# A change to a kernel

A Trainium2 kernel in Tile. Each change is traced through the code before it is run; then its result is given, and at the end why.

## The inputs

From the reference program:

~~~python
D_MODEL = 1024
BATCH = 1
SEQ = 256
DEPTH = 2
D_MIX = D_MODEL
HEAD_DIM = 64
A_HEADS = 4
A_WIDTH = A_HEADS * HEAD_DIM
A_CHUNK = 128
B_HEADS = 8
B_DK = 64
B_DV = 64
B_WIDTH = B_HEADS * B_DV
B_CONV = 4
B_CHUNK = 64
C_HEADS = 4
C_DK = 32
C_DV = 64
C_KEY = C_HEADS * C_DK
C_WIDTH = C_HEADS * C_DV
C_RANK = 16
C_TAU = 16.0
C_CHUNK = 64
D_FF = 2816
ALPHA = (2.0 * DEPTH) ** 0.25
BETA_INIT = (8.0 * DEPTH) ** -0.25
EPS = 1e-5
SPLITS = (A_WIDTH, A_WIDTH,
          3 * B_WIDTH, B_WIDTH, B_HEADS, B_HEADS,
          C_KEY, C_KEY, C_WIDTH, C_WIDTH, C_RANK)
D_IN = sum(SPLITS)
DEPTH_2 = 1
MIX_WIDTH = D_MODEL
A_WIDTH_2 = MIX_WIDTH // 2
B_WIDTH_2 = MIX_WIDTH - A_WIDTH_2
A_HEADS_2 = A_WIDTH_2 // HEAD_DIM
B_HEADS_2 = B_WIDTH_2 // (2 * HEAD_DIM)
DIL_PATTERNS = ((128, 1), (512, 4), (2048, 16))
BAND_BLOCK = 128
Q_BLOCK = 128
N_EXPERTS = 32
TOP_K = 4
D_FF_2 = D_MODEL
SWIGLU_LIMIT = 7.0
SWIGLU_ALPHA = 1.702
MOE_BLOCK = 128
RMS_EPS = 1e-6
def setup_inputs(seed=0):
    out = dict(first_inputs(seed))
    for name, value in second_inputs(seed + 1).items():
        if name != "x":
            out[name + "_2"] = value
    return out
def setup_inputs(seed=0):
    import zlib
    import numpy as np
    out = dict(_drawn_inputs(seed))
    spreads = {}
    factors = {'sgu_ln_g': 5.6,
     'sgu_ln_b': 8.0,
     'gla_gate_up': 2.705,
     'gla_gate_b': 5.015,
     'gla_norm_g': 2.787,
     'norm1_g_2': 3.433,
     'a_q_norm_g_2': 8.0,
     'a_k_norm_g_2': 8.0,
     'b_q_norm_g_2': 6.852,
     'b_k_norm_g_2': 6.672,
     'lambda_q1_2': 62.232,
     'lambda_k1_2': 200.0,
     'lambda_q2_2': 3.185,
     'diff_norm_g_2': 4.298,
     'b_router_2': 17.279,
     'b_gate_up_2': 38.856,
     'b_down_2': 48.944,
     'norm2_g_2': 2.814}
    for name, (base, spread) in spreads.items():
        noise = np.random.default_rng([zlib.crc32(name.encode()), seed]).standard_normal(out[name].shape)
        drawn = base * np.exp(spread * noise) if base else spread * noise
        out[name] = jnp.asarray(drawn.astype(out[name].dtype))
    for name, factor in factors.items():
        out[name] = (out[name] * factor).astype(out[name].dtype)
    return out
~~~

## The kernel

This version passes the check below. Parts that the changes do not touch are left out, as marked.

~~~python
import itertools
import math
from contextlib import ExitStack
import concourse.bass as bass
import concourse.tile as tile
from concourse import mybir
from concourse._compat import with_exitstack
F32 = mybir.dt.float32
F32R = mybir.dt.float32r
AF = mybir.ActivationFunctionType
OP = mybir.AluOpType
AX = mybir.AxisListType
PSUM = bass.MemoryType.PSUM
P = 128
D = 1024
KD = D // P
# ... lines 17 to 21 left out
def drain(steps):
    for _ in steps:
# ... lines 24 to 26 left out
class Kernel:
# ... lines 28 to 45 left out
    def n(self, s):
        self.uid += 1
        return f"{s}_{self.uid}"
# ... lines 49 to 52 left out
    def consts(self):
# ... lines 54 to 57 left out
        self.xT = self.xp.tile([P, KD, 2 * T], F32R, tag="xT", name="xT")
# ... lines 59 to 81 left out
        self.after = c.tile([P, P], F32, name="after")
        nc.vector.scalar_tensor_tensor(self.after, io, 0.0, self.same, op0=OP.is_lt, op1=OP.mult)
# ... lines 84 to 125 left out
    def up_block(self, w, ab, h, l):
        nc = self.nc
        for k in range(KD):
            nc.tensor.matmul(w[:, ab], h[:, k], self.xT[:, k], start=(k == 0), stop=False)
            nc.tensor.matmul(w[:, ab, :T], l[:, k], self.xT[:, k, :T], start=False, stop=(k == KD - 1))
    def conv_block(self, w, h, l):
        mm = self.nc.tensor.matmul
        for k in range(KD):
# ... lines 134 to 136 left out
            mm(w, l[:, k], xh, start=False, stop=(k == KD - 1))
    def up_block_t(self, w, ab, h, l, t):
        half = lambda x: x.rearrange("p (s i) -> p s i", s=2)[:, :, t * P : (t + 1) * P]
        for k in range(KD):
            self.nc.tensor.matmul(half(w[:, ab]), h[:, k], half(self.xT[:, k]), start=(k == 0), stop=False)
            self.nc.tensor.matmul(half(w[:, ab]), l[:, k], half(self.xT[:, k]), start=False, stop=(k == KD - 1))
# ... lines 143 to 175 left out
    def to_T(self, src, t, ks=range(KD), psum=None):
# ... lines 177 to 189 left out
    def residual(self, acc, t, scale):
        for q in range(2):
            x = self.xn[t][:, q * 512 : (q + 1) * 512]
            self.nc.vector.scalar_tensor_tensor(acc[q], x, scale, acc[q], op0=OP.mult, op1=OP.add)
    def add_norm(self, pool, t, acc, eps, g, b, y):
        nc = self.nc
        st = pool.tile([P, 2, 6], F32, tag="ln_s", name=self.n("st"), bufs=2)
        for h in range(2):
            nc.vector.bn_stats(st[:, h], acc[h])
# ... lines 199 to 202 left out
        for h, s in enumerate(hs):
            nc.vector.scalar_tensor_tensor(y[:, s], acc[h], mv[:, 0:1], g[:, s], op0=OP.subtract, op1=OP.mult)
# ... lines 205 to 215 left out
    def ffn(self, w1, w3, w2, ln_g, ln_b, defer=2, extra=2, ahead=None, then=None, hook={}, after=None):
# ... lines 217 to 220 left out
        with self.tc.tile_pool(name=self.n("ffn"), bufs=2, reuse_waits="tile") as pool:
            acc = [[self.bank() for _ in range(2)] for _ in range(2)]
# ... lines 223 to 245 left out
            def products(gT, j, t, q, h, l, first, stop):
                gh = gT[:, j, t * P : (t + 1) * P]
                gl = gT[:, j, T + t * P : T + (t + 1) * P]
                mm = lambda g, w, start, stop: nc.tensor.matmul(acc[t][q], g, w[:, 0, q * 512 : (q + 1) * 512], start=start, stop=stop, skip_group_check=True)
# ... lines 250 to 252 left out
            def down(c, gT):
# ... lines 254 to 256 left out
                for j in range(2):
                    h, l = self.split(r[:, j : j + 1], pools=pools if c >= NCH - extra else None)
                    if late:
                        kept.append((gT, j, h, l))
                    for t in range(1 if late else 2):
                        for q in range(2):
                            products(gT, j, t, q, h, l, c == 0 and j == 0, (c in (0, NCH - 1)) and j == 1)
                        if c == 0 and j == 1:
                            self.residual(acc[t], t, 2.0 * ALPHA)
            def norm(t):
                self.add_norm(pool, t, acc[t], 4e-5, g_row, b_row, pool.tile([P, D], F32, tag="ln_y", name=self.n("y"), bufs=1))
            kept, prev = [], None
            for c in range(NCH):
# ... lines 270 to 273 left out
                hook.get(c, lambda: None)()
# ... lines 275 to 303 left out
    def natural(self, srcs, n, parts=None):
        w, hl = self.wide(), list(parts or ())
        def products(ks, t):
            for k in ks:
# ... lines 308 to 312 left out
                self.nc.tensor.matmul(w[:, t, :n], xl, h, start=False, stop=(k == KD - 1))
        if parts:
            for t in range(2):
                products(range(KD), t)
# ... lines 317 to 351 left out
    def mixing(self, l, ahead, after):
        nc, a, tc = self.nc, self.a, self.tc
        cols = lambda c0, c1: a["w_in"][l][:, c0:c1]
        with tc.tile_pool(name=self.n("mix"), bufs=1, reuse_waits="tile") as mp, tc.tile_pool(name=self.n("md"), bufs=1, space=bass.MemoryType.DRAM) as dp:
# ... lines 356 to 377 left out
            next(gla)
            zs = [mp.tile([P, 512], F32, name=f"zs{t}") for t in range(2)]
            sgu = self.sgu(cols)
            def gates():
# ... lines 382 to 385 left out
                yield
            acc = []
            def out(ks):
                acc.extend(self.wide() for _ in range(2))
                for k0 in ks:
                    for t in range(2):
                        self.to_T(self.mix[t], t, range(k0, k0 + 2))
                    yield from self.out_gemm(acc, a["w_out"][l], self.xT, (k0,), k0 == ks[0], False, ALPHA)
            fill = itertools.chain(gla, sgu, gates(), out((0, 6)))
            rest = lambda: next(fill, None)
# ... lines 396 to 406 left out
            def products(ks, t, qs):
                for k in ks:
                    xh, xl = (self.xT[:, k, at + t * P : at + (t + 1) * P] for at in (0, T))
                    for q in qs:
                        h, lo = (x[:, 0, q * 512 : (q + 1) * 512] for x in hl[k - 2])
                        for x, w, stop in ((xh, h, False), (xh, lo, False), (xl, h, k == 5)):
                            nc.tensor.matmul(acc[t][:, q], x, w, start=False, stop=stop, skip_group_check=True)
            def norm(t):
                self.add_norm(mp, t, [acc[t][:, 0], acc[t][:, 1]], 1e-5, g_row, b_row, self.b4("y"))
# ... lines 416 to 437 left out
    def out_gemm(self, acc, w, xT, ks, first, last, scale=None, gain=None):
        nc = self.nc
        for k0 in ks:
# ... lines 441 to 443 left out
            for j in range(2):
# ... lines 445 to 448 left out
                for t in range(2):
                    xh = xT[:, k, t * P : (t + 1) * P]
                    xl = xT[:, k, T + t * P : T + (t + 1) * P]
                    mm = lambda q, x, w, start, stop: nc.tensor.matmul(acc[t][:, q], x, w[:, 0, q * 512 : (q + 1) * 512], start=start, stop=stop, skip_group_check=True)
# ... lines 453 to 456 left out
                    if closed:
                        self.residual([acc[t][:, 0], acc[t][:, 1]], t, scale)
                self.beside()
                yield
# ... lines 461 to 473 left out
    def sgu(self, cols):
# ... lines 475 to 478 left out
        for t in range(2):
# ... lines 480 to 489 left out
            uvs.append(uv)
        yield
        for t in range(2):
# ... lines 493 to 500 left out
            yield
# ... lines 502 to 510 left out
    def gla(self, n1, vr):
# ... lines 512 to 550 left out
        yield
# ... lines 552 to 564 left out
        yield
        S = [None] * 4
        for n in range(3):
            t, c = n // 2, n % 2
            r = slice(c * 64, c * 64 + 64)
            b = self.bank()
            nc.tensor.matmul(b[:, :256], kdec[r, t], vr[t][r, 0:256], start=True, stop=True)
            S[n + 1] = mp.tile([P, 256], F32, tag="gS", name=self.n("gS"), bufs=3)
            nc.vector.tensor_tensor(S[n + 1].rearrange("p (h i) -> p h i", h=4), b[:, :256].rearrange("p (h i) -> p h i", h=4),
                                    hd[:, :, None].to_broadcast([P, 4, 64]), op=OP.mult)
            if n:
                nc.vector.scalar_tensor_tensor(S[n + 1], S[n], eb[:, n * 64 + 63 : n * 64 + 64], S[n + 1], op0=OP.mult, op1=OP.add)
        yield
        for t in range(2):
            b = self.bank()
            for c in range(2):
                n = 2 * t + c
                r = slice(c * 64, c * 64 + 64)
                if n:
                    nc.tensor.matmul(b[r, :256], qd[:, n * 64 : n * 64 + 64], S[n], start=True, stop=False, skip_group_check=True)
                for h in range(4):
                    nc.tensor.matmul(b[r, h * 64 : h * 64 + 64], pT[r, t * 256 + h * 64 : t * 256 + h * 64 + 64], vr[t][r, h * 64 : h * 64 + 64],
                                     start=(n == 0 and h == 0), stop=True, skip_group_check=True)
            o = self.b2("go")[:, :256]
            nc.scalar.activation(o, b[:, :256], AF.Copy)
            self.gate_out(o, vr[t][:, 256:512], 4, self.mix[t][:, 768:1024])
            yield
    def conv(self, cols, b0, eng=None):
        nc, mp = self.nc, self.mp
        cw = lambda k, blk: self.pcol[:, k * 12 + blk : k * 12 + blk + 1]
        eng = eng or nc.vector
        o = self.b4("cv").rearrange("p (b i) -> p b i", b=4)
        for half in range(2):
            blk = b0 + 2 * half
            r = self.piece(cols(512 + blk * P, 512 + (blk + 2) * P).rearrange("(k p) f -> p k f", p=P))
            w = self.wide()
            for j in range(2):
                self.conv_block(w[:, 0, j * T : (j + 1) * T], *self.split(r[:, :, j * P : (j + 1) * P]))
            self.beside()
            pre = self.b2("pre").rearrange("p (b i) -> p b i", b=2)
            nc.scalar.activation(pre, w[:, 0].rearrange("p (b i) -> p b i", b=2), AF.Copy)
            cv = self.b2("cv").rearrange("p (b i) -> p b i", b=2)
            for j in range(2):
                eng.tensor_scalar(cv[:, j], pre[:, j], cw(3, blk + j), None, op0=OP.mult)
                for i in range(3):
                    eng.scalar_tensor_tensor(cv[:, j, 3 - i :], pre[:, j, : T - 3 + i], cw(i, blk + j), cv[:, j, 3 - i :], op0=OP.mult, op1=OP.add)
            nc.scalar.activation(o[:, 2 * half : 2 * half + 2], cv, AF.Silu)
        return o
    def unit(self, x, bias):
        nc = self.nc
        sq = self.b4("sq").rearrange("p (b i) -> p b i", b=4)
        nc.scalar.activation(sq, x, AF.Square)
        rs = self.b4("rs").rearrange("p (b i) -> p b i", b=4)
        for q in range(2):
            b = self.bank()
            for j in range(2):
                nc.tensor.matmul(b[:, j * T : (j + 1) * T], self.same, sq[:, 2 * q + j], start=True, stop=True)
            nc.scalar.activation(rs[:, 2 * q : 2 * q + 2], b.rearrange("p (b i) -> p b i", b=2), AF.Ln, bias=self.e6)
        nc.scalar.activation(rs, rs, AF.Exp, scale=-0.5, bias=bias)
        out = []
        for t in range(2):
            out.append(self.held("KQ", "KQ", 4).rearrange("p (b i) -> p b i", b=4))
            ts = slice(t * P, (t + 1) * P)
            nc.vector.tensor_tensor(out[t], x[:, :, ts], rs[:, :, ts], op=OP.mult)
        return out
    def ada_start(self):
        nc, a, sp = self.nc, self.a, self.modp
        ct = sp.tile([P, P], F32, name="ct")
        nc.gpsimd.memset(ct, 0.0)
        nc.gpsimd.dma_start(ct[0:8, :], a["c_2"].rearrange("o (k p) -> (o k) p", p=P))
        yield
        b = self.wide()[:, 0]
        nc.tensor.transpose(b[:, :P], ct, self.ident)
        sc = sp.tile([P, 8], F32, name="sc")
        nc.scalar.activation(sc, b[:, :8], AF.Silu)
        self.sc, self.mod = sc, []
    def ada(self, r, pool):
        nc, a, sp = self.nc, self.a, self.modp
        if r == 0:
            yield from self.ada_start()
        m = sp.tile([P, 512], F32, name=f"mod{r}")
        br = sp.tile([P, 512], F32, tag="modt", name=f"bada{r}")
# ... lines 647 to 663 stand in the diff
        nc.vector.tensor_tensor(m, w, br, op=OP.add)
        self.mod.append(m)
        yield
    def gain_rows(self, A, name, scratch):
        self.row_into(scratch, self.a[name])
        yield
        self.nc.vector.scalar_tensor_tensor(A, A, 1.0, scratch, op0=OP.add, op1=OP.mult)
        yield
    def mod_out(self):
        self.mods = self.ctx.enter_context(self.tc.tile_pool(name="mods", bufs=1, space=bass.MemoryType.DRAM)).tile([3, 4, 512], F32, name="mods")
        for r, m in enumerate(self.mod):
            for j in range(4):
                self.nc.gpsimd.dma_start(self.mods[r, j : j + 1], m[32 * j : 32 * j + 1, :])
    def mod_row(self, r, ix):
        src = self.mods[ix // 2, 2 * (ix % 2) : 2 * (ix % 2) + 2].rearrange("a f -> (a f)")
        self.nc.gpsimd.dma_start(r, bass.AP(tensor=src.tensor, offset=src.offset, ap=[[0, P], [1, D]]))
        return r
    def second_consts(self, sp):
        nc = self.nc
        I32 = mybir.dt.int32
        self.biasA = sp.tile([P, 8, 384], F32, name="biasA")
        self.biasB = sp.tile([P, 4, 384], F32, name="biasB")
        di, mi = (self.biasB[:, i].bitcast(I32) for i in range(2))
        tmp = self.raw.tile([P, 2048], F32, tag="raw", name=self.n("raw"))
        d, cnt, mf, neg, ln = (tmp[:, i * 384 : (i + 1) * 384] for i in range(5))
        nc.gpsimd.iota(di[:, 0:128], pattern=[[-1, 128]], base=0, channel_multiplier=1)
        nc.gpsimd.iota(di[:, 128:384], pattern=[[-1, 256]], base=128, channel_multiplier=1)
        nc.vector.tensor_copy(d, di)
        nc.vector.tensor_scalar(cnt, d, 128.0, None, op0=OP.is_le)
        for m in (3, 15):
            nc.vector.tensor_scalar(mi, di, m, None, op0=OP.bitwise_and)
            nc.vector.tensor_copy(mf, mi)
            nc.vector.scalar_tensor_tensor(cnt, mf, 0.0, cnt, op0=OP.is_equal, op1=OP.add)
        nc.vector.tensor_scalar(neg, d, 0.0, -1e30, op0=OP.is_lt, op1=OP.mult)
        nc.vector.tensor_scalar(ln, cnt, 1.0, -1e30, op0=OP.is_lt, op1=OP.mult)
        nc.vector.tensor_tensor(ln, ln, neg, op=OP.add)
        for at, val in ((2.0, math.log(2.0)), (3.0, math.log(1.5))):
            nc.vector.tensor_scalar(mf, cnt, at, val, op0=OP.is_ge, op1=OP.mult)
            nc.vector.tensor_tensor(ln, ln, mf, op=OP.add)
        for h in range(8):
            nc.vector.scalar_tensor_tensor(self.biasA[:, h], d, -(2.0 ** -(h + 1)), ln, op0=OP.mult, op1=OP.add)
        for h in range(4):
            nc.vector.scalar_tensor_tensor(self.biasB[:, h], d, -(2.0 ** (-2 * (h + 1))), neg, op0=OP.mult, op1=OP.add)
    def mod_norm(self, t, src, A, B, h, sq, psum=None):
        nc = self.nc
        ss = self.sp.tile([P, 1], F32, tag="mn_s", name=self.n("mn_s"), bufs=2)
        nc.scalar.activation(sq, src, AF.Square, accum_out=ss)
        r = self.rstd(self.sp, ss, 1e-6, scale=1.0 / D)
        hs = [slice(q * 512, (q + 1) * 512) for q in range(2)]
        for s in hs:
            nc.vector.tensor_tensor(h[:, s], src[:, s], A[:, s], op=OP.mult)
        for s in hs:
            nc.vector.scalar_tensor_tensor(h[:, s], h[:, s], r, B[:, s], op0=OP.mult, op1=OP.add)
        self.to_T(h, t, psum=psum)
    def attention_loads(self, ap):
        nc, a = self.nc, self.a
        gt = ap.tile([P, P], F32, name="gt")
        nc.gpsimd.memset(gt, 0.0)
        for i, name in enumerate(("a_q_norm_g_2", "a_k_norm_g_2", "b_q_norm_g_2", "b_k_norm_g_2")):
            for c in range(2):
                nc.gpsimd.dma_start(gt[i : i + 1, c * 64 : c * 64 + 64], a[name])
        lq = ap.tile([P, 4, 64], F32, name="lq")
        for i, name in enumerate(("lambda_q1_2", "lambda_k1_2", "lambda_q2_2", "lambda_k2_2")):
            self.row_into(lq[:, i], a[name][0])
        dg = self.rows(ap, a["diff_norm_g_2"][0], 128, "dg")
        self.att_par = gt, lq, dg
    def route_loads(self, pool, scratch):
        nc, a = self.nc, self.a
        wr = scratch.tile([P, KD, 32], F32, name="wr")
        nc.gpsimd.dma_start(wr, a["w_router_2"][0].rearrange("(k p) e -> p k e", p=P))
        br = self.rows(pool, a["b_router_2"][0], 32, "br")
        w = pool.tile([P, KD, 2, 32], F32R, name="wrs")
        nc.scalar.activation(w[:, :, 0], wr, AF.Copy)
        nc.vector.tensor_tensor(w[:, :, 1], wr, w[:, :, 0].bitcast(F32), op=OP.subtract)
        self.route_par = br, w.rearrange("p k s e -> p k (s e)")
    def attention(self, after_norm, rb, ob, NE, N2, ahead):
        nc, a = self.nc, self.a
        with self.tc.tile_pool(name="att", bufs=1, reuse_waits="tile") as ap:
            gt, lq, dg = self.att_par
            xT2 = ap.tile([P, KD, 2 * T], F32R, name="xT2")
# ... lines 744 to 746 left out
            self.beside = lambda: stages.pop(0)() if stages else None
            self.rows2 = after_norm()
            gain2 = self.gain_rows(self.rows2[0], "norm2_g_2", rb.tile([P, D], F32, tag="sq", name="gain2"))
            next(gain2)
# ... lines 751 to 753 left out
            next(gain2)
# ... lines 755 to 859 left out
            def at(*steps):
                stages.append(lambda: [f(*x) for f, *x in steps])
# ... lines 862 to 881 left out
            acc = [self.wide() for _ in range(2)]
            at((a_scores, 1)), at((a_values, 0)), at((a_scores, 2)), at((a_values, 1), (a_scores, 3))
            at((a_values, 2)), at((a_values, 3))
            drain(self.out_gemm(acc, a["w_out_2"][0], xT2, (4, 6, 0), True, False, 1.0, g1))
            r = self.scaled(self.piece(a["w_out_2"][0][2 * P : 4 * P, :].rearrange("(k p) f -> p k f", p=P)), g1)
            hl = [self.split(r[:, j : j + 1]) for j in range(2)]
            for t in range(2):
                for q in range(2):
                    for k in (2, 3):
                        xh, xl = (xT2[:, k, o + t * P : o + (t + 1) * P] for o in (0, T))
                        h, lo = (x[:, 0, q * 512 : (q + 1) * 512] for x in hl[k - 2])
                        for x, w, stop in ((xh, h, False), (xh, lo, False), (xl, h, k == 3)):
                            nc.tensor.matmul(acc[t][:, q], x, w, start=False, stop=stop, skip_group_check=True)
        return acc
# ... lines 896 to 899 left out
        self.before = c.tile([P, P], F32, name="before")
        nc.vector.tensor_tensor(self.before, self.causal, self.ident, op=OP.subtract)
# ... lines 902 to 905 left out
    def route(self, mp, acc, rb, N2):
# ... lines 907 to 911 left out
        self.xT = mp.tile([P, KD, 2 * T], F32R, name="xT3")
# ... lines 913 to 916 left out
        for t in range(2):
            src = acc[t].rearrange("p a b -> p (a b)")
            self.mod_norm(t, src, *rows, h2[t], rb.tile([P, D], F32, tag="sq", name=self.n("sq")))
            for k in range(KD):
                for i, at in enumerate((0, T)):
                    x = self.xT[:, k, at + t * P : at + (t + 1) * P]
                    nc.tensor.matmul(w[:, t].rearrange("p s e -> p (s e)"), x, wr[:, k], start=(k + i == 0), stop=(k + i == KD))
# ... lines 924 to 970 left out
    def moe_order(self):
        gu, dn = self.a["w_gate_up_2"][0], self.a["w_down_2"][0]
        for e in range(33):
            if e < 32:
                yield from (gu[e][k * P : (k + 1) * P, :].rearrange("(o p) f -> p o f", p=P) for k in range(KD))
            if e:
                yield from (dn[e - 1][q * 256 : (q + 1) * 256, :].rearrange("(k p) f -> p k f", p=P) for q in range(4))
    def moe_slots(self, ne, n2):
        while True:
            for _ in range(ne):
                yield self.rawE.tile([P, 2048], F32, tag="rawE", name=self.n("rawm"))
            x = self.xp.tile([P, 2, 2048], F32, tag="xT", name=self.n("rawm"))
            for i in range(2):
                yield x[:, i]
            for _ in range(4):
                yield self.raw.tile([P, 2048], F32, tag="raw", name=self.n("rawm"))
            for _ in range(n2):
                yield self.raw2.tile([P, 2048], F32, tag="raw2", name=self.n("rawm"))
    def prefetch(self, n, queue=None):
        for _ in range(n):
            src, r = next(self.order), next(self.slots)
            v = r.rearrange("p (k f) -> p k f", k=src.shape[1])
            (queue or self.nc.sync).dma_start(v, src)
            self.ready.append(v)
    def moe_piece(self, src):
# ... lines 996 to 1002 left out
        return self.ready.pop(0)
    def gather(self, place, n):
        nc, mo = self.nc, self.mo2
        XT = mo.tile([P, KD, 4 * 64], F32, tag="XT", name=self.n("XT"), bufs=2)[:, :, : n * 64]
# ... lines 1007 to 1009 left out
        for k0 in range(0, KD, 4):
# ... lines 1011 to 1021 left out
    def gated(self, oh, gate, n):
        G = []
        for t in range(2):
# ... lines 1025 to 1027 left out
            G.append(g)
        return G
    def gate_up(self, src, sel, XT):
        nc, mo = self.nc, self.mo2
        gu = self.wide()
        for k in range(KD):
# ... lines 1034 to 1051 left out
    def down(self, src, sel, act, G, acc, first, last):
# ... lines 1053 to 1074 left out
        for t in range(2):
            for c in range(2):
                r = slice(c * 64, c * 64 + 64)
                nc.tensor.matmul(acc[t][c], GT[r, t * P : (t + 1) * P], y[r, :], start=first, stop=first or last, skip_group_check=True)
        if first:
            for t in range(2):
                self.residual(acc[t], t, 1.0)
    def overflow(self, acc):
        nc, tc, a, mo = self.nc, self.tc, self.a, self.mo2
        most = nc.values_load(self.cnt[0:1, 32:33], min_val=0, max_val=T)
        with tc.If(most > 64):
            with tc.For_i(0, 32, 1) as e:
                have = nc.values_load(self.cnt[0:1, bass.ds(e, 1)], min_val=0, max_val=T)
                def part(r):
                    sel = mo.tile([P, 64], F32, tag="osel", name=self.n("osel"))
                    nc.vector.tensor_copy(sel, self.eye32[:, bass.ds(e, 1)].to_broadcast([P, 64]))
                    pl = mo.tile([P, 2, 1], F32, tag="opl", name=self.n("opl"))
                    gt = mo.tile([P, 2, 1], F32, tag="ogt", name=self.n("ogt"))
                    for t in range(2):
                        nc.vector.tensor_scalar(pl[:, t], self.place[:, t, bass.ds(e, 1)], -64.0 * r, None, op0=OP.add)
                        nc.vector.tensor_copy(gt[:, t], self.gate[:, t, bass.ds(e, 1)])
                    XT, oh = self.gather([pl[:, t] for t in range(2)], 1)
                    G = self.gated(oh, [gt[:, t] for t in range(2)], 1)
                    gu = lambda k: a["w_gate_up_2"][0][bass.ds(e, 1), k * P : (k + 1) * P, :].rearrange("o p f -> p o f")
                    dn = lambda q: a["w_down_2"][0][bass.ds(e, 1), q * 256 : (q + 1) * 256, :].rearrange("o (k p) f -> p (o k) f", p=P)
                    self.down(dn, sel, self.gate_up(gu, sel, XT), [g[:, 0] for g in G], acc, False, True)
                with tc.If(have > 64):
                    part(1)
                with tc.If(have > 128):
                    part(2)
                    part(3)
    def moe_loads(self):
        nc, a = self.nc, self.a
        self.bgu = self.mo.tile([P, 512], F32, name="bgu")
        for j in range(4):
            nc.sync.dma_start(self.bgu[32 * j : 32 * j + 32], a["b_gate_up_2"][0][:, j * 512 : (j + 1) * 512])
        self.bd = self.mo.tile([32, D], F32, name="bd")
        nc.sync.dma_start(self.bd, a["b_down_2"][0])
        self.g2 = self.mo.tile([P, 512], F32, name="g2")
        for c in range(2):
            g = self.mods[2, 2 + c]
            nc.sync.dma_start(self.g2[c * 64 : c * 64 + 64], bass.AP(tensor=g.tensor, offset=g.offset, ap=[[0, 64], [1, 512]]))
    def moe(self):
        nc, a = self.nc, self.a
        sets, prev = {}, None
        listed = lambda i: None
        sel = lambda e: self.eye32[:, e : e + 1].to_broadcast([P, 64])
        for e in range(33):
            if e < 32:
                if e % 4 == 0:
                    of = lambda x: [x[:, t, e : e + 4] for t in range(2)]
                    XT, oh = self.gather(of(self.place), 4)
                    if e == 0:
                        self.gates()
                    sets[e // 4] = XT, self.gated(oh, of(self.gate), 4)
                XT = sets[e // 4][0][:, :, (e % 4) * 64 : (e % 4) * 64 + 64]
                act = self.gate_up(listed, sel(e), XT)
            if e == 1:
                acc = [[self.bank() for _ in range(2)] for _ in range(2)]
            if e:
                G = [g[:, (e - 1) % 4] for g in sets[(e - 1) // 4][1]]
                self.down(listed, sel(e - 1), prev, G, acc, e == 1, e == 32)
            prev = act
        self.overflow(acc)
        for t in range(2):
            o = self.rawE.tile([P, 2048], F32, tag="rawE", name=self.n("out"))
            for c in range(2):
                cs = slice(c * 512, (c + 1) * 512)
                if c:
                    nc.scalar.activation(o[:, cs], acc[t][c], AF.Copy)
                else:
                    nc.vector.tensor_copy(o[:, cs], acc[t][c])
                nc.sync.dma_start(self.out[0, t * P : (t + 1) * P, cs], o[:, cs])
    def run(self):
        tc, nc, a, ctx_E, NE, N2 = self.tc, self.nc, self.a, self.ctx, 2, 8
        self.moe_consts()
        self.load_x()
        ffn = lambda l, i, ln, **k: self.ffn(a[f"ffn{i}_w1"][l], a[f"ffn{i}_w3"][l], a[f"ffn{i}_w2"][l], a[f"ln{ln}_g"][l], a[f"ln{ln}_b"][l], ahead=self.ahead, **k)
        to_ffn = lambda l, i: lambda: self.up_ahead(a[f"ffn{i}_w1"][l], a[f"ffn{i}_w3"][l])
        columns = lambda srcs, n: lambda: [x for q in range(2) for x in self.natural_parts(srcs, n, q)]
# ... lines 1155 to 1161 stand in the diff
                w = a["w_in"][l]
                with_ada(2 * l, ffn, l, 1, 1, loads=lambda: self.mixing_loads(l, pool), after=columns([w[:, 2560:2832], w[:, 3344:3360]], 288))
                self.mixing(l, self.ahead, to_ffn(l, 2))
            if l == 0:
                with_ada(1, ffn, l, 2, 3, after=to_ffn(1, 1))
        self.mod_out()
        self.early.close()
        self.rawE = ctx_E.enter_context(tc.tile_pool(name="rawE", bufs=NE, side="right", reuse_waits="tile"))
        rb = self.dense.enter_context(tc.tile_pool(name="rowp", bufs=1, side="right", reuse_waits="tile"))
        rows = lambda *ixs: [self.mod_row(rb.tile([P, D], F32, tag=f"row{i}", name=f"row{ix}"), ix) for i, ix in enumerate(ixs)]
        rows1 = rows(1, 0)
        h = [rb.tile([P, D], F32, tag=f"h{t}", name=f"h{t}") for t in range(2)]
        scratch = lambda: rb.tile([P, D], F32, tag="sq", name=self.n("sq"))
        with tc.tile_pool(name="bias", bufs=1, side="right", reuse_waits="tile") as bp:
            self.route_loads(rb, bp)
            self.attention_loads(bp)
            gain1 = self.gain_rows(rows1[0], "norm1_g_2", scratch())
            next(gain1)
            ffn(1, 2, 3, defer=2, extra=1, after=columns([a["w_in_2"][0][:, 1536:2048]], 512), then=lambda t: self.mod_norm(t, self.xn[t], *rows1, h[t], scratch()),
                hook={3: lambda: self.second_consts(bp), 5: lambda: next(gain1)})
            acc = self.attention(lambda: rows(4, 3), rb, h, NE, N2, self.ahead)
        self.splits.close()
        with tc.tile_pool(name="mo", bufs=1) as self.mo:
            self.moe_loads()
            with tc.tile_pool(name="raw2", bufs=N2, reuse_waits="tile") as self.raw2:
                with tc.tile_pool(name="route", bufs=1, reuse_waits="tile") as rt:
                    self.route(rt, acc, rb, N2)
                self.dense.close()
                with tc.tile_pool(name="mo2", bufs=1, side="right", reuse_waits="tile") as self.mo2:
                    self.moe()
class Gdn:
    def __init__(self, kernel):
        self.k, self.nc, self.mp, self.dp = kernel, kernel.nc, kernel.mp, kernel.dp
        self.b2, self.b4, self.bank, self.held = kernel.b2, kernel.b4, kernel.bank, kernel.held
    def gates(self, n1, dtb, nega):
        nc, mp, k = self.nc, self.mp, self.k
        xg = mp.tile([P, 2, 16], F32, name="xg")
        nc.vector.tensor_copy(xg[:, :, 0:8], n1[:, :, 0:8])
        nc.vector.tensor_tensor(xg[:, :, 8:16], n1[:, :, 8:16], bc(dtb[:, None, :], [P, 2, 8]), op=OP.add)
        e = mp.tile([P, 2, 16], F32, name="xg_e")
        nc.scalar.activation(e, xg, AF.Abs)
        nc.scalar.activation(e, e, AF.Exp, scale=-1.0)
        nc.scalar.activation(e, e, AF.Ln, bias=1.0)
        lb = mp.tile([P, 2, 8], F32, name="lb")
        nc.vector.scalar_tensor_tensor(lb, xg[:, :, 0:8], 0.0, e[:, :, 0:8], op0=OP.min, op1=OP.subtract)
        beta = mp.tile([P, 2, 8], F32, name="beta")
        nc.scalar.activation(beta, lb, AF.Exp)
        lg = mp.tile([P, 2, 8], F32, name="lg")
        nc.vector.scalar_tensor_tensor(lg, xg[:, :, 8:16], 0.0, e[:, :, 8:16], op0=OP.max, op1=OP.add)
        nc.vector.tensor_tensor(lg, lg, bc(nega[:, None, :], [P, 2, 8]), op=OP.mult)
        b = self.bank()
        bv = b[:, :64].rearrange("p (t c h) -> p t c h", t=2, c=4)
        for t in range(2):
            for c, lhs in enumerate((k.incl, k.after, k.half[:, 0], k.half[:, 1])):
                nc.tensor.matmul(bv[:, t, c], lhs, lg[:, t], start=True, stop=True)
        ea = self.ea = mp.tile([P, 2, 4, 8], F32, name="ea")
        nc.scalar.activation(ea, bv, AF.Exp)
        self.kdf = mp.tile([P, 2, 8], F32, name="kdf")
        nc.vector.tensor_tensor(self.kdf, ea[:, :, 1], beta, op=OP.mult)
        self.Fs, self.Fi = [], []
        for t in range(2):
            R = self.b2("R")
            nc.gpsimd.tensor_tensor(v8(R), bc(k.mi[:, None, :], [P, 8, 64]), bc(lg[:, t, :, None], [P, 8, 64]), op=OP.mult)
            b = self.bank()
            nc.tensor.matmul(b, k.after, R, start=True, stop=True)
            d = v8(self.b2("dec"))
            nc.scalar.activation(d, v8(b), AF.Exp)
            nc.gpsimd.tensor_tensor(d, d, bc(beta[:, t, :, None], [P, 8, 64]), op=OP.mult)
            self.Fs.append(v8(self.held("F", "Fs", 4)))
            self.Fi.append(v8(self.held("F", "Fi", 4)))
            nc.gpsimd.tensor_tensor(self.Fs[t], d, bc(k.ms[:, None, :], [P, 8, 64]), op=OP.mult)
            nc.gpsimd.tensor_tensor(self.Fi[t], d, bc(k.mi[:, None, :], [P, 8, 64]), op=OP.mult)
    def pairs(self, A, B, t, out):
        banks = [self.bank()[:, :256].rearrange("p (a i) -> p a i", a=4) for _ in range(2)]
        for p in range(4):
            for c in range(2):
                for h in range(2):
                    r, cs = slice(h * 64, h * 64 + 64), slice(c * 64, c * 64 + 64)
                    self.nc.tensor.matmul(banks[h][cs, p], A[t][r, p, cs], B[t][r, p, cs], start=True, stop=True)
        for h in range(2):
# ... lines 1242 to 1295 left out
    def natural(self, vT):
        nc, k, ea = self.nc, self.k, self.ea
        self.X, self.kd = [], []
        for t in range(2):
# ... lines 1300 to 1309 left out
            self.X.append(X)
            self.kd.append(kd)
# ... lines 1312 to 1316 left out
    def solve(self, rest):
        nc, X = self.nc, self.X
        NT, z = [], []
        for t in range(2):
# ... lines 1321 to 1324 left out
            NT.append(v8(self.b4("NT")))
# ... lines 1326 to 1330 left out
        for t in range(2):
            z.append(v8(self.b4("z")))
# ... lines 1333 to 1343 left out
        for t in range(2):
# ... lines 1345 to 1348 left out
            self.Ut.append(self.held("KQ", "Ut", 4))
# ... lines 1350 to 1354 left out
            self.WT.append(self.held("F", "WT", 4).rearrange("p (a i) -> p a i", a=4))
# ... lines 1356 to 1411 left out
def kernel(**inputs):
# ... lines 1413 to 1424 left out
    for i, (shape, dtype) in enumerate(_OUTS):
        dt = _mybir.dt.from_np(_np.dtype(dtype))
        outs.append(nc.dram_tensor(f"out_{i}_dram", shape, dt, kind="ExternalOutput").ap())
# ... lines 1428 to 1432 left out
~~~

## The check

Each version is built for the chip and then run in the instruction-level simulator with its race detector on. The run must end, and the outputs must be finite and agree with the reference within bounds. A version can fail by a data race, a semaphore race, a deadlock, NaN or inf, wrong values, a read of memory that it has not written, or a refusal by the build. The simulator fills memory that was never written with NaN and refuses most reads of bytes that still belong to an earlier tile. Tile gives a tile its slot at its first write; tiles of one tag take their slots in the order in which the code first writes them, while other ready work may be reordered; a deadlock over slots is found when the kernel is built. The race detector takes semaphore waits and drains, with what follows from them, as order. Queue order serves between TensorE's matmuls and transposes, except in the row-tile case below; on another engine it does not order a compute instruction's write after an earlier compute instruction's read, whatever the distance. It also counts as data races, when nothing orders them, two engines on one PSUM bank and 32-partition quadrant, reads included; two matmuls from different row tiles of one tiling mode into one bank and quadrant; and two Pool instructions in which different Q7 cores both read or both write the same 16 partitions, the cores being counted from each operand's start partition. A wait on an engine's compute instruction covers its earlier compute instructions. Most reads of SBUF or PSUM bytes last written under another tensor's name are refused, padding included.

## Change 1, to the kernel above

~~~diff
--- before.py
+++ after.py
@@ -647,17 +647,25 @@
         src = a["b_ada_2"]
         nc.gpsimd.dma_start(br, bass.AP(tensor=src.tensor, offset=src.offset + r * 2048, ap=[[512, 4], [0, 32], [1, 512]]))
         acc = pool.tile([P, 4, 512], F32, tag="ada", name=self.n("ada"))
-        for k in range(KD):
+        def load(k):
             for hf in range(2):
-                v = pool.tile([P, 2, 512], F32, tag="adaw", name=self.n("adaw"), bufs=3)
+                v = pool.tile([P, 2, 512], F32, tag="adaw", name=self.n("adaw"), bufs=4)
                 c0 = r * 2048 + hf * 1024
                 nc.sync.dma_start(v, a["w_ada_2"][0][k * P : (k + 1) * P, c0 : c0 + 1024].rearrange("p (j f) -> p j f", j=2))
-                o = acc[:, 2 * hf : 2 * hf + 2]
-                nc.gpsimd.tensor_scalar(v if k else o, v, self.sc[:, k : k + 1], None, op0=OP.mult)
+                pieces.append(v)
+        pieces = []
+        load(0)
+        yield
+        for k in range(KD):
+            if k < KD - 1:
+                load(k + 1)
+            for hf in range(2):
+                v, o = pieces.pop(0), acc[:, 2 * hf : 2 * hf + 2]
                 if k:
-                    nc.gpsimd.tensor_tensor(o, o, v, op=OP.add)
-            if k:
-                yield
+                    nc.vector.scalar_tensor_tensor(o, v, self.sc[:, k : k + 1], o, op0=OP.mult, op1=OP.add)
+                else:
+                    nc.vector.tensor_scalar(o, v, self.sc[:, 0:1], None, op0=OP.mult)
+            yield
         w = self.wide()[:, 0]
         for j in range(4):
             nc.tensor.matmul(w[32 * j : 32 * j + 32, :], self.ones[:, :32], acc[:, j], start=True, stop=True, tile_position=(0, 32 * j))
@@ -1155,7 +1163,7 @@
         def with_ada(r, f, *x, loads=lambda: None, **k):
             with tc.tile_pool(name=self.n("ada"), bufs=1, reuse_waits="tile") as pool:
                 steps = self.ada(r, pool)
-                f(*x, hook={1: loads, **{c: lambda: next(steps, None) for c in range(2, 12)}}, **k)
+                f(*x, hook={c: lambda c=c: (next(steps, None), c == 1 and loads()) for c in range(1, 12)}, **k)
         self.ahead = None
         for l in range(2):
             with tc.tile_pool(name=self.n("par"), bufs=1) as pool:
~~~

### Trace

1. The diff, hunk by hunk.
   - `ada`: the weight loads move into `load(k)`, which fills a `pieces` list. Tag `adaw` goes from `bufs=3` to `bufs=4`.
   - `ada`: `load(0)` and a new `yield` come before the k loop. `load(k + 1)` runs one step ahead.
   - `ada`: the Pool multiply and add become VectorE `scalar_tensor_tensor` for k>0 and `tensor_scalar` for k=0, writing `acc` (tag `ada`, `[P, 4, 512]`).
   - `ada`: `if k: yield` becomes an unconditional `yield`.
   - `with_ada`: the hook keys go from 2..11, with `loads` at key 1, to 1..11. Key 1 steps the generator and then calls `loads`.

2. Operands of the new arithmetic. `v` is `[P, 2, 512]` fp32 in SBUF, `o` is `acc[:, 2 * hf : 2 * hf + 2]` of the same shape, and `self.sc[:, k : k + 1]` is a `[P, 1]` fp32 scalar.
   - All start at partition 0, so the two SBUF inputs share a quadrant. The Trainium skill's VectorE page ties its hang to two SBUF inputs that start in different quadrants, so that clause does not apply.
   - `o` as both input and output has identical addresses element for element.
   - For k=0 only `v` is read and `o` is written, so `acc` is initialised before k=1 reads it. Each half hf=0,1 covers two of the four rows.
   - The cross-engine edges (sync DMA to VectorE, VectorE to TensorE) are Tile's to draw from the tile accesses. This closes.

3. Slots of `adaw`. Can four slots block?
   - Before k=0, `load(0)` holds two pieces.
   - At k=0, `load(1)` makes four; two are popped and consumed.
   - At k=3, `load(4)` takes the slots of the k=2 pieces, whose readers were issued in the previous step.
   - At k=7 there is no load, and the last two are popped. The list ends empty after 16 pieces.
   - At most four are live, and first writes follow code order. No cycle over slots appears.

4. Space. One more slot is 2*512*4 = 4096 bytes per partition while the `ada` pool is open. The other pools' totals lie partly in omitted lines, so no full sum can be formed, and no refusal follows from the print.

5. The late-bound names in the hook. `lambda c=c:` binds c. `loads` is the argument of `with_ada`. At c=1 the tuple evaluates `next(steps, None)` first and then `loads()`, while all other keys skip it. `loads` still runs once, at c=1.

6. How many `next` calls does one generator need before `self.mod.append(m)` runs? Old code:
   - For r=1 and r=2 the yields at k=1..7 take seven calls, and the eighth runs the matmuls, the add and the append.
   - For r=0, `ada_start` has one more `yield`, after the `ct` load, so nine calls.
   
   New code:
   - For r=1 and r=2, one call ends at the yield after `load(0)`, eight end at k=0..7, and the tenth runs the append.
   - For r=0, call 1 ends inside `ada_start`, call 2 after `load(0)`, calls 3 to 10 after k=0..7, and call 11 runs the append.

7. How many calls does the hook deliver? The call is `hook.get(c, lambda: None)()` within `for c in range(NCH):`.
   - `down(c, gT)` treats `j in range(2)` blocks of 128 rows per chunk, so a chunk is 256 of `D_FF = 2816`, and 2816 / 256 = 11. `NCH - 1` is used as the last chunk. Hence c runs 0..10.
   - The definition of `NCH` is among omitted lines, but this product fixes it.
   - Old keys 2..10 gave nine calls, exactly what r=0 needed; key 11 was never reached. This agrees with the passing code.
   - New keys 1..10 give ten calls.

8. Following r=0 by hand in the new code: c=1 issues the `ct` memset and load; c=2 transposes, makes `sc`, sets `self.mod` to `[]`, loads `br` and calls `load(0)`; c=3 does k=0; c=6 does k=3; c=10 does k=7 and yields. The eleventh call would need c=11.
   - Does anything finish the generator? The hunk prints `with_ada` whole: after `f(...)` comes `self.ahead = None`, at the outer level. No `drain(steps)` stands there.
   - The omitted remainder of `ffn` shows no further hook call in print.
   - So the four `tile_position` matmuls, the bias add and the append never run for r=0.

9. For r=1 and r=2, ten calls at c=1..10 end just after the append. They finish. `self.mod` was made in r=0's second call, so no attribute is missing. It ends with two entries, mod1 and mod2, not three.

10. The consumers. `mod_out` makes `mods` as `[3, 4, 512]` in DRAM and enumerates `self.mod`: r=0 receives mod1, r=1 receives mod2, and `mods[2]` receives nothing.
    - `rows1 = rows(1, 0)` reads `mods[0]`: written bytes, but of the wrong third.
    - `rows(4, 3)` in `attention` reads ix=4 as `mods[4 // 2, 0:2]`, that is `mods[2, 0:2]`, which no instruction wrote.
    - `moe_loads` reads `self.mods[2, 2 + c]`, also unwritten.
    - Those bytes are either NaN fill or remains of an earlier DRAM pool such as the `md` pools. The wrong-third rows would also give wrong values, but only at the final comparison, later than these reads.

11. Weighing. The VectorE rewrite and the four-slot rotation close (steps 2 and 3). Space is not decidable from print. The missing eleventh call is certain on every schedule, since it is Python control flow at trace time. The expected first symptom is the DMA of `mod_row` reading `mods[2]`, which was never written. NaN spreading from that row is the next most likely form, and wrong values come after it. Only an unprinted extra hook call in `ffn` would undo this.

Verdict before the run: it reads memory that it has not written, or goes out of bounds (chance of passing: 8 in 100).

### Result

The version produced NaN or inf.

~~~text
NonfiniteError: mods_8698 has 131072 nan elements, 100%
~~~

## Trying a fix

Steps 6 to 10 found it: 131072 is 128 partitions times 1024, the `mod_row` broadcast of unwritten `mods[2, 0:2]`. The unconditional `yield` costs r=0 its append. Ending k=7 without it fits ten calls and keeps the append at its former hook; a trailing drain would move it.

~~~diff
--- before.py
+++ after.py
@@ -666,5 +666,6 @@
                 else:
                     nc.vector.tensor_scalar(o, v, self.sc[:, 0:1], None, op0=OP.mult)
-            yield
+            if k < KD - 1:
+                yield
         w = self.wide()[:, 0]
         for j in range(4):
~~~

For r=0, call ten at c=10 now runs k=7, the matmuls and the append; for r=1 and r=2 call nine does so at c=9. These are the PSUM positions of the passing kernel, and all three entries of `mods` get written in order. No tile or byte is added. The early NaN may have hidden a race or a later fault, but the VectorE operands and the four slots look sound. Chance of passing: 88 in 100.

The patched version passed the check.

The run confirms that ten calls now suffice for r=0; it was not run on a chip. The patch cures the fault: the append is reached, and no ordering is added. It gives up the pause between the last k step and the four matmuls; the early load and the VectorE arithmetic stay. `next(steps, None)` in `with_ada` would still let an unfinished generator pass unnoticed, so a check there is worth adding.

## Why change 1 failed

The deciding rule is code arithmetic: a generator's side effects after the `yield` at which it stopped happen only if another call comes; here the append stands before the generator's final `yield`. Before the change, `if k: yield` made r=0 need nine calls, and keys 2 to 10 gave nine, with none to spare. NaN in unwritten memory is the simulator's rule. A chip would be harmed as well (not run): stale bytes would stand in `mods[2]`, and the first two blocks would carry the wrong vectors.

The trace in hindsight. The forecast of a failure was right, and so was its cause. The verdict named the class of a read of unwritten memory, while the run reported NaN, the form that step 11 put second. Steps 6 to 8 decided it, and step 10 carried the shortage to `mods[2]`; these hold. Step 7 rested on the left-out `NCH`, and the two runs bear it out: the failure shows that r=0 got fewer than eleven calls, and the passing patched version, which needs ten, shows that it got ten. Step 8 leaned on unprinted `ffn` lines having no further hook call, and the NaN settles that. Step 10 left open NaN fill or old bytes; the message shows NaN throughout. Step 4's space doubt is settled too, since the patched version keeps `bufs=4`. The misplaced rows of mod1 and mod2 are gone in the patched version, because r=0 appends there first.

To carry over. When a change alters the `yield`s of a generator that a fixed set of hooks steps, or those hooks, count the calls needed to reach its last side effect for the longest caller, here r=0 with `ada_start`, against the hooks that are really reached.
